# Redistribution of the gate/up weight statistics over the prompt blocks in the weight plan (STAT and STAT_FROM tables)

A Trainium2 kernel in Tile, reviewed for correctness before it was run.

## The reference

~~~python
import jax, jax.numpy as jnp
from jax import lax
import numpy as np
D_MODEL = 1024
BATCH = 1
SEQ = 2048
DEPTH = 1
DEC_BATCH = 1
DEC_SEQ = 64
PAST_LEN = 4096
CHUNK = 64
D_MIX = D_MODEL
D_DELTA = D_MIX // 2
D_POOL = D_MIX - D_DELTA
N_DHEADS = 4
HEAD_DIM = D_DELTA // N_DHEADS
D_QKV = 3 * D_DELTA
CONV_W = 4
POOL_WINDOWS = (2, 4, 8, 16)
N_POOL_GROUPS = len(POOL_WINDOWS)
POOL_GROUP = D_POOL // N_POOL_GROUPS
POOL_HIST = max(POOL_WINDOWS) - 1
D_IN = D_QKV + D_DELTA + 2 * N_DHEADS + D_POOL
D_FF = -(-8 * D_MODEL // (3 * 256)) * 256
EPS = 1e-6
kernel_name = "hybrid_gdn_pool_stream_step"
def rmsnorm(x, w):
    xf = x.astype(jnp.float32)
    y = xf * lax.rsqrt(jnp.mean(xf * xf, axis=-1, keepdims=True) + EPS)
    return (y * w.astype(jnp.float32)).astype(x.dtype)
def l2norm(x):
    return x * lax.rsqrt(jnp.sum(x * x, axis=-1, keepdims=True) + EPS)
def causal_short_conv(u, prev, w):
    L = u.shape[1]
    ext = jnp.concatenate([prev.astype(u.dtype), u], axis=1)
    out = ext[:, 0:L] * w[0]
    for j in range(1, CONV_W):
        out = out + ext[:, j:j + L] * w[j]
    return jax.nn.silu(out), ext[:, -(CONV_W - 1):]
def gated_delta_chunked(q, k, v, g, beta, s0, chunk):
    B, H, L, dk = q.shape
    n = L // chunk
    r = lambda t: t.reshape(B, H, n, chunk, *t.shape[3:])
    q, k, v, g, beta = r(q), r(k), r(v), r(g), r(beta)
    G = jnp.cumsum(g, axis=-1)
    idx = jnp.arange(chunk)
    lower_incl = idx[:, None] >= idx[None, :]
    lower_strict = idx[:, None] > idx[None, :]
    gamma = jnp.exp(jnp.where(lower_incl, G[..., :, None] - G[..., None, :], -jnp.inf))
    kb = k * beta[..., None]
    Lm = jnp.where(lower_strict, jnp.einsum('bhncd,bhnsd->bhncs', kb, k) * gamma, 0.0)
    eye = jnp.eye(chunk, dtype=jnp.float32)
    T = lax.linalg.triangular_solve(eye + Lm, jnp.broadcast_to(eye, Lm.shape),
                                    left_side=True, lower=True)
    u = jnp.einsum('bhncs,bhnsv->bhncv', T, v * beta[..., None])
    w = jnp.einsum('bhncs,bhnsk->bhnck', T, kb * jnp.exp(G)[..., None])
    qk = jnp.einsum('bhncd,bhnsd->bhncs', q, k) * gamma
    q_dec = q * jnp.exp(G)[..., None]
    k_tail = k * jnp.exp(G[..., -1:] - G)[..., None]
    d_last = jnp.exp(G[..., -1])
    mv = lambda t: jnp.moveaxis(t, 2, 0)
    def step(S, xs):
        u_c, w_c, qk_c, qd_c, kt_c, dl_c = xs
        v_new = u_c - jnp.einsum('bhck,bhkv->bhcv', w_c, S)
        o_c = jnp.einsum('bhck,bhkv->bhcv', qd_c, S) + jnp.einsum('bhcs,bhsv->bhcv', qk_c, v_new)
        S = S * dl_c[..., None, None] + jnp.einsum('bhck,bhcv->bhkv', kt_c, v_new)
        return S, o_c
    S, o = lax.scan(step, s0, (mv(u), mv(w), mv(qk), mv(q_dec), mv(k_tail), mv(d_last)))
    o = jnp.moveaxis(o, 0, 2).reshape(B, H, L, v.shape[-1])
    return o, S
def multiscale_pool(u, prev, pos0, pool_w, pool_scale):
    B, L, _ = u.shape
    ext = jnp.concatenate([prev.astype(u.dtype), u], axis=1)
    extf = ext.astype(jnp.float32)
    cs = jnp.concatenate([jnp.zeros((B, 1, D_POOL), jnp.float32), jnp.cumsum(extf, axis=1)], axis=1)
    pos = pos0 + jnp.arange(L)
    outs = []
    for gi, win in enumerate(POOL_WINDOWS):
        sl = slice(gi * POOL_GROUP, (gi + 1) * POOL_GROUP)
        s = cs[:, POOL_HIST + 1:POOL_HIST + 1 + L, sl] - cs[:, POOL_HIST + 1 - win:POOL_HIST + 1 - win + L, sl]
        cnt = jnp.minimum(win, pos + 1).astype(jnp.float32)
        outs.append(s / cnt[None, :, None] - extf[:, POOL_HIST:, sl])
    d = jnp.stack(outs, axis=2)
    y = jnp.einsum('blgc,gcd->blgd', d, pool_w.astype(jnp.float32)).reshape(B, L, D_POOL)
    y = y * pool_scale.astype(jnp.float32)
    return y.astype(u.dtype), ext[:, -POOL_HIST:]
def hybrid_layer(x, conv_prev, s_prev, pool_prev, pos0, chunk, norm1_w, w_in, conv_w, a_log,
                 dt_bias, onorm_w, pool_w, pool_scale, w_out, norm2_w, w_gate, w_up, w_down):
    B, L, _ = x.shape
    h = rmsnorm(x, norm1_w)
    proj = h @ w_in
    o1 = D_QKV
    o2 = o1 + D_DELTA
    o3 = o2 + N_DHEADS
    o4 = o3 + N_DHEADS
    qkv_pre, z, a, b, u_pool = proj[..., :o1], proj[..., o1:o2], proj[..., o2:o3], proj[..., o3:o4], proj[..., o4:]
    qkv, conv_new = causal_short_conv(qkv_pre, conv_prev, conv_w)
    qkv = qkv.astype(jnp.float32).reshape(B, L, 3, N_DHEADS, HEAD_DIM).transpose(2, 0, 3, 1, 4)
    q = l2norm(qkv[0]) * (HEAD_DIM ** -0.5)
    k = l2norm(qkv[1])
    v = qkv[2]
    g = -jnp.exp(a_log.astype(jnp.float32)) * jax.nn.softplus(a.astype(jnp.float32) + dt_bias.astype(jnp.float32))
    beta = jax.nn.sigmoid(b.astype(jnp.float32))
    o, s_new = gated_delta_chunked(q, k, v, g.transpose(0, 2, 1), beta.transpose(0, 2, 1),
                                   s_prev.astype(jnp.float32), chunk)
    o = o.transpose(0, 2, 1, 3)
    o = rmsnorm(o, onorm_w) * jax.nn.silu(z.astype(jnp.float32).reshape(B, L, N_DHEADS, HEAD_DIM))
    o_delta = o.reshape(B, L, D_DELTA).astype(x.dtype)
    o_pool, pool_new = multiscale_pool(u_pool, pool_prev, pos0, pool_w, pool_scale)
    x = x + jnp.concatenate([o_delta, o_pool], axis=-1) @ w_out
    h = rmsnorm(x, norm2_w)
    x = x + (jax.nn.silu(h @ w_gate) * (h @ w_up)) @ w_down
    return x, conv_new, s_new.astype(x.dtype), pool_new
def setup_inputs(seed: int = 0) -> dict:
    key = jax.random.key(seed)
    ks = jax.random.split(key, 24)
    nrm = lambda k, shape, s: jax.random.normal(k, shape, jnp.float32) * s
    dt = jnp.exp(jax.random.uniform(ks[8], (DEPTH, N_DHEADS), jnp.float32, np.log(1e-3), np.log(0.1)))
    return {
        "x_prompt": nrm(ks[0], (BATCH, SEQ, D_MODEL), 1.0),
        "x_sample": nrm(ks[1], (DEC_BATCH, DEC_SEQ, D_MODEL), 1.0),
        "state_conv": nrm(ks[2], (DEPTH, DEC_BATCH, CONV_W - 1, D_QKV), 1.0),
        "state_delta": nrm(ks[3], (DEPTH, DEC_BATCH, N_DHEADS, HEAD_DIM, HEAD_DIM), 0.3),
        "state_pool": nrm(ks[4], (DEPTH, DEC_BATCH, POOL_HIST, D_POOL), 1.0),
        "norm1_w": 1.0 + nrm(ks[5], (DEPTH, D_MODEL), 0.05),
        "w_in": nrm(ks[6], (DEPTH, D_MODEL, D_IN), D_MODEL ** -0.5),
        "conv_w": nrm(ks[7], (DEPTH, CONV_W, D_QKV), CONV_W ** -0.5),
        "a_log": jnp.log(jax.random.uniform(ks[9], (DEPTH, N_DHEADS), jnp.float32, 1.0, 16.0)),
        "dt_bias": dt + jnp.log(-jnp.expm1(-dt)),
        "onorm_w": 1.0 + nrm(ks[10], (DEPTH, HEAD_DIM), 0.05),
        "pool_w": nrm(ks[11], (DEPTH, N_POOL_GROUPS, POOL_GROUP, POOL_GROUP), POOL_GROUP ** -0.5),
        "pool_scale": 1.0 + nrm(ks[12], (DEPTH, D_POOL), 0.1),
        "w_out": nrm(ks[13], (DEPTH, D_MIX, D_MODEL), D_MIX ** -0.5),
        "norm2_w": 1.0 + nrm(ks[14], (DEPTH, D_MODEL), 0.05),
        "w_gate": nrm(ks[15], (DEPTH, D_MODEL, D_FF), D_MODEL ** -0.5),
        "w_up": nrm(ks[16], (DEPTH, D_MODEL, D_FF), D_MODEL ** -0.5),
        "w_down": nrm(ks[17], (DEPTH, D_FF, D_MODEL), D_FF ** -0.5),
        "normf_w": 1.0 + nrm(ks[18], (D_MODEL,), 0.05),
    }
def reference(x_prompt, x_sample, state_conv, state_delta, state_pool, norm1_w, w_in, conv_w, a_log,
              dt_bias, onorm_w, pool_w, pool_scale, w_out, norm2_w, w_gate, w_up, w_down, normf_w):
    bp = x_prompt.shape[0]
    dec_len = x_sample.shape[1]
    hp, hs = x_prompt, x_sample
    cp, sp, pp, cs, ss, ps = [], [], [], [], [], []
    for l in range(DEPTH):
        lw = (norm1_w[l], w_in[l], conv_w[l], a_log[l], dt_bias[l], onorm_w[l], pool_w[l],
              pool_scale[l], w_out[l], norm2_w[l], w_gate[l], w_up[l], w_down[l])
        zc = jnp.zeros((bp, CONV_W - 1, D_QKV), x_prompt.dtype)
        zs = jnp.zeros((bp, N_DHEADS, HEAD_DIM, HEAD_DIM), jnp.float32)
        zp = jnp.zeros((bp, POOL_HIST, D_POOL), x_prompt.dtype)
        hp, c1, s1, p1 = hybrid_layer(hp, zc, zs, zp, 0, CHUNK, *lw)
        hs, c2, s2, p2 = hybrid_layer(hs, state_conv[l], state_delta[l], state_pool[l], PAST_LEN, dec_len, *lw)
        cp.append(c1); sp.append(s1); pp.append(p1)
        cs.append(c2); ss.append(s2); ps.append(p2)
    y_prompt = rmsnorm(hp, normf_w)
    y_sample = rmsnorm(hs, normf_w)
    return (y_prompt, y_sample, jnp.stack(cp), jnp.stack(sp), jnp.stack(pp),
            jnp.stack(cs), jnp.stack(ss), jnp.stack(ps))
_drawn_inputs = setup_inputs
def setup_inputs(seed=0):
    import zlib
    import numpy as np
    out = dict(_drawn_inputs(seed))
    spreads = {}
    factors = {'onorm_w': 2.68}
    for name, (base, spread) in spreads.items():
        noise = np.random.default_rng([zlib.crc32(name.encode()), seed]).standard_normal(out[name].shape)
        drawn = base * np.exp(spread * noise) if base else spread * noise
        out[name] = __import__('jax').numpy.asarray(drawn.astype(out[name].dtype))
    for name, factor in factors.items():
        out[name] = (out[name] * factor).astype(out[name].dtype)
    return out
~~~

## The kernel before

This version passed the check below.

Parts that the change does not touch are left out, as marked.

~~~python
import collections
import copy
import heapq
from contextlib import ExitStack
import concourse.bass as bass
import concourse.tile as tile
from concourse import mybir
from concourse._compat import with_exitstack
F16 = mybir.dt.float16
BF16 = mybir.dt.bfloat16
F32 = mybir.dt.float32
F32R = mybir.dt.float32r
I32 = mybir.dt.int32
AF = mybir.ActivationFunctionType
ALU = mybir.AluOpType
AX = mybir.AxisListType
PSUM = bass.MemoryType.PSUM
DRAM = bass.MemoryType.DRAM
P = 128
D = 1024
KT = D // P
SEQ = 2048
DEC = 64
NTOK = SEQ + DEC
C = 128
NF = 22
EPS = 1e-6
NH = 4
WIN = (2, 4, 8, 16)
HP = 15
PB = (512, 512, 512, 512)
NB = tuple(n + (DEC if j == 0 else 0) for j, n in enumerate(PB))
T0 = tuple(sum(NB[:j]) for j in range(len(NB)))
NBLK = len(PB)
MB = max(NB)
SO = PB[0] + 3
PSO = PB[0] + HP
# ... lines 38 to 40 left out
YX = PB[0] + 3 + DEC
PX = PB[0] + 2 * HP + DEC
SUBS2 = ((0, N2), (N2, N2))
FGROUPS = (4, 4, 4, 4, 4, 2)
PLAIN = ((0, 5), (1, 5))
FW = ("11", "S1", "S2", "12", "S3", "S4", "22")
FH = ("11", "T1", "T2", "21", "T3", "22", "T4")
OUT_AFTER = 1
class Op:
    __slots__ = ("eng", "call", "rank", "occ", "lat", "ldw", "preds", "reads", "succs", "left", "ready", "start", "order", "size", "tiles", "store", "port", "kind", "took", "due")
class Machine:
    SYNC = {"tensor": 0.055, "vector": 0.033, "scalar": 0.033, "gpsimd": 0.08, "sync": 0.028}
    OWN = {"vector": 0.035, "scalar": 0.033, "gpsimd": 0.1}
# ... lines 54 to 64 left out
    def span(ap):
# ... lines 66 to 69 left out
        if ap.space == DRAM:
            W = t.shape[-1]
# ... lines 72 to 75 left out
        W = pat[0][0]
        row, lo = divmod(off, W)
        runs, n = [0], 1
        for st, c in sorted(((st, c) for st, c in pat[1:] if c > 1 and st)):
            if st <= n:
                n = (c - 1) * st + n
            else:
                runs = [r + i * st for r in runs for i in range(c)]
        return t.name, row, row + pat[0][1], tuple(((lo + r) * size, (lo + r + n) * size) for r in runs)
    def note(self, eng, name, args, kw):
        op = Op()
# ... lines 87 to 171 left out
    STATE = "tiles", "slots", "queue", "parked", "later", "early", "free", "last", "at", "busy", "wire", "gone"
# ... lines 173 to 345 left out
class Pool:
    def __init__(self, machine, pool, early=False, behind=False):
        self.machine, self.pool, self.early, self.behind = machine, pool, early, behind
    def tile(self, shape, dtype, tag, name=None, bufs=1):
        t = self.pool.tile(shape, dtype, tag=tag, name=name, bufs=bufs)
        self.machine.tile(t.tensor.name, (id(self.pool), tag), bufs, self.early, self.behind)
        return t
@with_exitstack
def hybrid_kernel(ctx, tc, a, o):
# ... lines 355 to 411 left out
    def pool(name, where=ctx, early=False, behind=False, **kw):
        return Pool(machine, where.enter_context(tc.tile_pool(name=name, bufs=1, **kw)), early, behind)
    cpool, wpool, opool = pool("cpool"), pool("wpool"), pool("opool")
    dpool = ctx.enter_context(tc.tile_pool(name="dpool", bufs=1, space=DRAM))
# ... lines 416 to 420 left out
    x2d = dpool.tile([KT, P, NTOK], F32, tag="x2d", name="x2d")
    wpd = dpool.tile([KT, P, 512], F32, tag="wpd", name="wpd")
    od = dpool.tile([KT, P, PB[-2]], F32, tag="od", name="od")
    wsd = {"win": dpool.tile([21, 2, P, 1024], F32, tag="wnd", name="wnd"),
           "wout": dpool.tile([KT, 2, P, 1024], F32, tag="wod", name="wod")}
    gsd = {nm: dpool.tile([NF, P, 1024], F16, tag=f"g{nm}", name=f"g{nm}") for nm in KEEP}
    hpd = dpool.tile([NB2, 7, 4, P, N2], F32, tag="hpd", name="hpd")
    def psmm(name):
# ... lines 429 to 431 left out
        return psp.tile([P, 512], F32, tag=tag, name=name, bufs=n)
    psg = psmm
    def bank(i, name):
        return psp.tile([P, 512], F32, tag=f"b{i}", name=name, bufs=1)
    x0 = [opool.tile([P, 4, NB[0]], F32, tag="op", name=f"x0_{i}", bufs=2) for i in range(2)]
    S0 = (0, NB[0] // 2), (NB[0] // 2, NB[0] // 2)
    CW = a["consts"].shape[1]
    consts = cp1.tile([P, CW], F32, tag="consts", name="consts")
    ones = cpool.tile([P, P], F32, tag="ones", name="ones")
# ... lines 441 to 444 left out
    onesr = cpool.tile([P, P], F32R, tag="onesr", name="onesr")
    nc.vector.tensor_copy(onesr, ones)
    epsc = cpool.tile([P, 1], F32, tag="epsc", name="epsc")
    nc.vector.memset(epsc, EPS)
    onec = cpool.tile([P, 1], F32, tag="onec", name="onec")
    nc.vector.memset(onec, 1.0)
    qeps = cpool.tile([P, 1], F32, tag="qeps", name="qeps")
    nc.vector.memset(qeps, P * EPS * EPS)
    nw = cpool.tile([P, 3 * KT], F32, tag="nw", name="nw")
    nc.sync.dma_start(out=nw, in_=a["nw"])
    wst = cpool.tile([P, 2 * NF + 1], F32, tag="wst", name="wst")
    wsc = cpool.tile([P, 8], F32, tag="wsc", name="wsc")
# ... lines 457 to 462 left out
    for j in range(NBLK):
        win = [("win", m) for m in range(21)]
        at = 5 + 4 * OUT_AFTER
        if j < NBLK - 1:
# ... lines 467 to 471 left out
            for i, x in enumerate(row):
                made.append(x)
                for f in STAT.get(j, ()):
                    if i == max(STAT_FROM[j], size * (f - STAT[j][0] + 1) // (len(STAT[j]) + 1)):
                        made.append(("sum", f))
            row = made + [("scale",)] * (j == max(STAT))
            plan += row
        else:
# ... lines 480 to 507 left out
    def wtiles(nm, second=False):
        pool, x = (wq["pool"], "2") if second else (wpool, "")
        at = state["at"]
        return (lambda: pool.tile([P, 512], F32, tag="wraw" + x, name=f"wr{nm}_{at}", bufs=3 if second else 4),
                lambda: pool.tile([P, 2, 512], F32R, tag="wsp" + x, name=f"ws{nm}_{at}", bufs=4))
# ... lines 513 to 597 left out
    def split_early(f):
# ... lines 599 to 602 left out
        for nm, at, x, y, op in (("22", "22", None, None, None), ("S1", "22", "21", "22", ALU.add), ("11", "11", None, None, None),
# ... lines 604 to 607 left out
            t = gp.tile([P, 2, 512], F16, tag="wpre", name=f"we{nm}_{f}", bufs=2)
# ... lines 609 to 701 left out
    def stream_x(src, nm, t0, tag="xs"):
        def get(k, lo, n):
            t = wpool.tile([P, 512], F32, tag=tag, name=f"{nm}{k}_{t0 + lo}", bufs=XBUFS[tag])
# ... lines 705 to 707 left out
    def rstd_pe(tag, r, src, subs, pool, ttag, tbufs):
        for lo, n in subs:
            rs = r[:, lo : lo + n]
            ps = psg(f"rp{tag}{lo}")
            for k in range(KT):
                sq = pool.tile([P, n], F32, tag=ttag, name=f"sq{k}{tag}{lo}", bufs=tbufs)
# ... lines 714 to 723 left out
    def rstd(tag, r, src, subs, pool, ttag, tbufs):
        for lo, n in subs:
            rs = r[:, lo : lo + n]
            for k in range(KT):
# ... lines 728 to 730 left out
                else:
                    sq = pool.tile([P, n], F32, tag=ttag, name=f"sq{k}{tag}{lo}", bufs=tbufs)
# ... lines 733 to 737 left out
            colsum(ps[:, :n], rs, *(pool.tile([P, n], F32R, tag=ttag, name=f"{i}{tag}{lo}", bufs=tbufs) for i in ("hi", "lo")))
# ... lines 739 to 744 left out
    def norm_stats(B):
        if B.j == 1:
            B.r = wpool.tile([P, 512], F32, tag="xc", name="rn1", bufs=XBUFS["xc"])
        else:
            B.r = cpool.tile([P, TB2], F32, tag="r", name=f"rn{B.j}")
# ... lines 750 to 754 left out
    def norm_apply(B):
        hh = [bp.tile([P, 4, 2, MB], F32R, tag=f"h{i}", name=f"h{i}_{B.j}") for i in range(2)]
# ... lines 757 to 806 left out
    B = Block(0)
# ... lines 808 to 825 left out
    coef = cp1.tile([64, 1], F32, tag="coef", name="coef")
    act(coef, alog, AF.Exp)
    ts(coef, coef, -1.0, None, ALU.mult)
    selp = cp1.tile([P, 4, 1], F32R, tag="selp", name="selp")
    nc.vector.tensor_copy(selp, names["sel"].unsqueeze(2))
    seln = cp1.tile([P, 4, 1], F32R, tag="seln", name="seln")
    ts(seln, names["sel"].unsqueeze(2), -1.0, None, ALU.mult)
    chist = cp1.tile([P, 12, 3], F32, tag="chist", name="chist")
    nc.vector.memset(chist, 0.0)
    phist = cp1.tile([P, 4, HP], F32, tag="phist", name="phist")
    nc.vector.memset(phist, 0.0)
    Sp = cp1.tile([P, NH, P], F32, tag="Sp", name="Sp")
# ... lines 838 to 845 left out
    class Front:
# ... lines 847 to 863 left out
        def rowmm(self, ps, start):
            G = self.B.Ghl
# ... lines 866 to 872 left out
        def negmm(self, ps):
            G = self.B.Ghl
# ... lines 875 to 877 left out
        def all(self):
            tag, chunk = self.tag, self.chunk
            two = lambda ps: ps[:, : 2 * C].rearrange("p (c n) -> p c n", n=C)
            gt = lambda shape, dt, t, bufs, n="": gp.tile(shape, dt, tag=t, name=f"{t.split('_')[0]}{n}_{tag}", bufs=bufs)
# ... lines 882 to 901 left out
            EG = lev(F32, "F", "e")
            act(EG, two(gb), AF.Exp)
            EL = self.EL = gt([P, NH if self.h is None else 2, 1], F32, "EL", NOUT)
# ... lines 905 to 919 left out
            U = lev(F32, "Gst")
# ... lines 921 to 931 left out
            TV = None
# ... lines 933 to 935 left out
            for l in range(nlev):
# ... lines 937 to 941 left out
                if l == 0:
                    idb = bc(id16, 2, C)
                    TV = lev(F16, "TV", "", [P, 2, 2, C])
# ... lines 945 to 960 left out
            T, V = TV[:, 0], TV[:, 1]
# ... lines 962 to 967 left out
            F = lev(F32, "F")
# ... lines 969 to 976 left out
            FV = lev(F16, "Yt", "g")
# ... lines 978 to 980 left out
            X = self.X = gt([P, 2, C], F32, "X", NX)
# ... lines 982 to 994 left out
    class Head:
# ... lines 996 to 1003 left out
        def norm(self, W, po, qsq):
            osq = gp.tile([P, 512], F32, tag="osq", name=f"osq_{self.tag}", bufs=2)
# ... lines 1006 to 1011 left out
            else:
                colsum(ps[:, :W], osq[:, :W], *(gp.tile([P, 512], F32R, tag="osh", name=f"os{i}_{self.tag}", bufs=2)[:, :W] for i in "hl"))
# ... lines 1014 to 1018 left out
        def squares(self, W):
            qsq = gp.tile([P, 512], F32, tag="osq", name=f"qsq_{self.tag}", bufs=2)
# ... lines 1021 to 1026 left out
        def prompt(self):
            tag, h, B = self.tag, self.h, self.B
            S = Sp[:, h, :]
            po = bank("o", f"po_{tag}")
            qsq = self.squares(512)
            for f in self.f:
                yield lambda: f.done
                for c in range(2):
                    pk = bank("k", f"pk{c}_{f.tag}")
                    mm(pk[:, :P], f.chunk(1, c), S, start=True, stop=True)
                    rhs = gp.tile([P, P], F32, tag="rhs", name=f"rhs{c}_{f.tag}", bufs=2)
# ... lines 1038 to 1040 left out
                    vn = gp.tile([P, P], F32, tag="vn", name=f"vn{c}_{f.tag}", bufs=2)
# ... lines 1042 to 1056 left out
        def sample(self):
# ... lines 1058 to 1061 left out
            vnm = gp.tile([P, PX], F32, tag="ext", name=f"vnm_{tag}", bufs=4)[:, :512].rearrange(
# ... lines 1063 to 1066 left out
            rhs = [gp.tile([P, P], F32, tag="rhs", name=f"rhs{c}_{tag}", bufs=2) for c in range(2)]
# ... lines 1068 to 1089 left out
    def rows(B, pab):
        j, YW, nch = B.j, B.YW, B.nch
        Ghl = B.Ghl = gp.tile([P, SO + P], F32R, tag="Ghl", name=f"Ghl{j}", bufs=2)
        EC = B.EC = gp.tile([P, 4, 12], F32, tag="EC", name=f"EC{j}", bufs=2)
        xr = gp.tile([64, YX], F32, tag="w2", name=f"xr{j}", bufs=2)
        er = gp.tile([64, YX], F32, tag="w2", name=f"er{j}", bufs=2)
# ... lines 1096 to 1108 left out
        Rt = gp.tile([P, SO + P], F32, tag="w2", name=f"Rt{j}", bufs=2)
# ... lines 1110 to 1127 left out
        NG = B.NG = gp.tile([P, 4, NH], F32, tag="NG", name=f"NG{j}", bufs=2)
        act(NG[:, :nch], pcs[:, :, :NH], AF.Copy, scale=-1.0)
        if B.dec:
            ECs = B.ECs = cp1.tile([P, 3, 2], F32, tag="ECs", name="ECs")
# ... lines 1132 to 1137 left out
    stash = [wpool.tile([P, 512], F32, tag="xc", name=f"st{i}", bufs=XBUFS["xc"]).rearrange("p (i n) -> p i n", i=2) for i in range(2)]
    def silu(Yt, nm):
        E = gp.tile([P, SO + P], F32, tag="w2", name=f"E{nm}", bufs=2)[:, : Yt.shape[1]]
# ... lines 1141 to 1144 left out
    def head_project(B, h, first=None):
# ... lines 1146 to 1148 left out
        Yqk = gp.tile([P, 2, 512], F32, tag="Yqk", name=f"Yqk{j}_{h}", bufs=NY)
        Yvz = gp.tile([P, 2, 512], F32, tag="Yvz", name=f"Yvz{j}_{h}", bufs=NY)
# ... lines 1151 to 1153 left out
        for i in range(3):
            m = 4 * i + h
            ext = gp.tile([P, PX], F32, tag="ext", name=f"ext{j}_{m}", bufs=4)
# ... lines 1157 to 1180 left out
    def pool_group(B, g, pp):
        j, PW, win = B.j, B.PW, WIN[g]
        pe = gp.tile([P, PX], F32, tag="ext", name=f"pe{j}_{g}", bufs=4)
# ... lines 1184 to 1192 left out
        while step < win:
            nx = gp.tile([P, PX], F32, tag="pw", name=f"pw{j}_{g}_{step}", bufs=2)
# ... lines 1195 to 1198 left out
        dd = gp.tile([P, PX], F32, tag="pw", name=f"pd{j}_{g}", bufs=2)
# ... lines 1200 to 1210 left out
    def fold_pool():
        for g in range(4):
            ts(poolw[:, g, :], poolw[:, g, :], psc[:, g : g + 1], None, ALU.mult)
            for i in range(2):
                t = wpool.tile([P, 512], F32, tag="xs", name=f"fw{g}_{i}", bufs=XBUFS["xs"])
# ... lines 1216 to 1224 left out
    def new_o(B, pool=None, tag="op", bufs=2):
        four = [(pool or opool).tile([P, 4, 2, MB], F32R, tag=tag or f"h{1 - k}", name=f"op{k}_{B.j}", bufs=bufs) for k in range(2)]
# ... lines 1227 to 1248 left out
    def stats2(b, pool, tag, tbufs):
        r = cpool.tile([P, TB2], F32, tag="r", name=f"r{b}")
# ... lines 1251 to 1260 left out
        def new(nm, k):
            return wpool.tile([P, 512], F32, tag="xs", name=f"x{nm}{k}_{b}", bufs=XBUFS["xs"])[:, :N2]
# ... lines 1263 to 1288 left out
    for j in range(NBLK):
# ... lines 1290 to 1297 left out
        if j == 0:
            nc.sync.dma_start(out=consts[:, SOON:], in_=a["consts"][:, SOON:])
            lm_f = gp.tile([P, 2, 512], F32, tag="Yqk", name="lm_f", bufs=NY).rearrange("p i (l n) -> p (i l) n", n=P)
            nc.sync.dma_start(out=lm_f, in_=a["lmask"])
            lmask = cp1.tile([P, 7, P], F16, tag="lmask", name="lmask")
            ts(lmask, lm_f[:, :7], 1.0 / FS, None, ALU.mult)
            negm = cp1.tile([P, P], BF16, tag="negm", name="negm")
            nc.vector.tensor_copy(negm, lm_f[:, 7])
            negm2 = cp1.tile([P, P], BF16, tag="negm2", name="negm2")
            nc.vector.tensor_copy(negm2, lm_f[:, 7])
            nc.vector.memset(negm2[:DEC, DEC:], -1e30)
            id16 = cp1.tile([P, P], F16, tag="id16", name="id16")
            nc.vector.tensor_copy(id16, ident)
            idfs = cp1.tile([P, P], F16, tag="idfs", name="idfs")
            ts(idfs, ident, FS, None, ALU.mult)
            idbf = cp1.tile([P, P], BF16, tag="idbf", name="idbf")
# ... lines 1314 to 1342 left out
    def load_h(b, names):
        for nm in names:
            for k in range(4):
                t = hq[nm][k]
                raw = wpool.tile([P, 512], F32, tag="xs", name=f"xh{nm}{k}_{b}", bufs=XBUFS["xs"])[:, :N2]
# ... lines 1348 to 1354 left out
    for k in (4, 5, 6, 7, 0, 1, 2, 3):
        t = wpool.tile([P, 512], F32, tag="xc", name=f"od{k}", bufs=XBUFS["xc"])
# ... lines 1357 to 1361 left out
    hA = [bp.tile([P, 6, 2, N2], F16, tag=f"h{i}", name=f"hA{i}") for i in range(2)]
    for i in range(12):
        hq.setdefault(FH[i // 4], []).append(hA[i // 6][:, i % 6])
    Chain(load_h(0, FH[:3]))
    drain(lambda: all(g.done for g in B.heads) and all(c.done for c in B.pools))
    out_proj(B)
    drain()
    for nm, t in (("cprompt", chist), ("pprompt", phist), ("csamp", schist), ("psamp", sphist)):
        nc.sync.dma_start(out=o[nm].rearrange("m p t -> p m t"), in_=t)
    for nm, t in (("dprompt", Sp), ("dsamp", Ss)):
        nc.sync.dma_start(out=o[nm].rearrange("h k v -> k h v"), in_=t)
    p1.close()
    f2 = pool("f2", behind=True)
    wq["pool"] = f2
    banks += [("mm", PSM), ("bk", 1), ("mm", PSM), ("bo", 1), ("mm", PSM)] + [(f"b{i}", 1) for i in range(NLEV)]
    for nm in FH[3:]:
        t = f2.tile([P, 4, 2, N2], F16, tag=f"h{nm}", name=f"hB{nm}")
        hq[nm] = [t[:, k] for k in range(4)]
    fill = Chain(load_h(0, FH[3:]))
    weights_ahead()
    def new_y(b):
        ys = [f2.tile([P, 2, N2], F32, tag=f"y{m}", name=f"y{m}_{b}") for m in range(KT)]
        for m, y in enumerate(ys):
            nc.sync.dma_start(out=y, in_=x2d[m, :, b * TB2 : (b + 1) * TB2].rearrange("p (s n) -> p s n", n=N2))
        return ys
    def final_norm(b, ys):
        for i in range(2):
            rf = cpool.tile([P, TB2], F32, tag="r", name=f"rf{b}_{i}")
            src = lambda k, *_: ys[k][:, i]
            yield from rstd(f"nf{b}_{i}_", rf, src, [(0, N2)], f2, "t", TB)
            for k in range(KT):
                put_y(b, ys, k, i, rf)
                yield LAT_STAT
    def put_y(b, ys, k, i, rf):
        y = ys[k][:, i]
        lo = b * TB2 + i * N2
        stt(y, y, nfw[:, k : k + 1], rf[:, :N2], ALU.mult, ALU.mult)
        nc.sync.dma_start(out=o["yT"][k, :, lo : lo + N2], in_=y)
    def last_norm(b, ys, i, done):
        rf = tmp(f"rf{b}_{i}")
        for k in range(KT):
            yield lambda: len(done) > k
            yield 0.8
            sq = rf if k == 0 else tmp(f"sq{k}nf{b}_{i}")
            act(sq, ys[k][:, i], AF.Square)
            if 0 < k < KT - 1:
                tt(out=rf, in0=rf, in1=sq, op=ALU.add)
        if i == 0:
            yield 1.5
        ps = psg(f"rpnf{b}_{i}")[:, :N2]
        mm(ps, ones, rf, start=True, stop=False)
        mm(ps, ones, sq, start=False, stop=True)
        act(rf, ps, AF.Ln, bias=epsc, scale=1.0 / D)
        act(rf, rf, AF.Exp, scale=-0.5)
        for k in range(KT):
            put_y(b, ys, k, i, rf)
            if i == 0:
                yield LAT_STAT
    def tmp(nm):
        return f2.tile([P, N2], F32, tag="t", name=nm, bufs=TB)
    def hurry(what, *args):
        machine.boost = HURRY
        what(*args)
        machine.boost = 0
    def by_half(n):
        return [(k, wi, 0) for k in range(n) for wi in (0, 1)] + [(k, 0, 1) for k in range(n)]
    def gate_up(b, f):
        w = weights("gu", f)
        tag = f"{b}_{f}"
        raw = f2.tile([P, 2, N2], F32, tag="hr", name=f"hr{tag}", bufs=3)
        def add(ps, nw, nh, first=False):
            for n, (i, wi, ai) in enumerate(by_half(4)):
                mm(ps, w[nw][:, wi, i * P : (i + 1) * P], hq[nh][i][:, ai, :], start=first and n == 0, stop=n == 11,
                   skip_group_check=not first)
                if n % 3 == 2:
                    pump()
        def sigmoid(e, x):
            act(e, x, AF.Exp, scale=minus)
            act(e, e, AF.Ln, bias=onec)
            act(e, e, AF.Exp, scale=-1.0)
        def finish(i, g, u):
            e = raw[:, i]
            stt(e, g, back, e, ALU.mult, ALU.mult)
            stt(e, u, back, e, ALU.mult, ALU.mult)
        x, y, z = (psg(f"p{i}_{tag}")[:, :N2] for i in "xyz")
        add(x, "11", "11", True)
        hurry(nc.scalar.copy, g1 := tmp(f"g1_{tag}"), x)
        add(y, "S1", "T1", True)
        hurry(nc.scalar.copy, u2 := tmp(f"u2_{tag}"), y)
        add(x, "S2", "T2")
        hurry(nc.scalar.copy, g2 := tmp(f"g2_{tag}"), x)
        add(z, "12", "21", True)
        hurry(tt, g1, z, g1, ALU.add)
        sigmoid(raw[:, 0], g1)
        add(x, "S3", "T3")
        hurry(tt, u2, x, u2, ALU.add)
        add(y, "S4", "22")
        hurry(tt, g2, y, g2, ALU.add)
        sigmoid(raw[:, 1], g2)
        finish(1, g2, u2)
        add(x, "22", "T4")
        finish(0, g1, x)
        return raw
    def down(b, gi, h3, ys, which, done):
        f0, G = groups[gi]
        for m in range(KT):
            w = weights("dn", m, f0, G)
            for i in which:
                ps = psmm(f"d{b}_{gi}_{m}_{i}")
                hs = list(zip(fpos[G], h3))
                for q, (k, wi, ai) in enumerate(by_half(G)):
                    c, t = hs[k]
                    mm(ps[:, :N2], w[:, wi, c * P : (c + 1) * P], t[:, ai, i * N2 : (i + 1) * N2],
                       start=q == 0, stop=q == 3 * G - 1)
                    if q % 3 == 2:
                        pump()
                y = ys[m][:, i]
                hurry(tt, y, y, ps[:, :N2], ALU.add)
            done.append(m)
    def factors(b, f, u, v):
        t = opool.tile([P, 13, N2], F32R, tag="op", name=f"hq{b}_{f}", bufs=2)
        low = f2.tile([P, N2], F32R, tag="h7", name=f"h7{b}_{f}", bufs=2)
        t = {nm: (t[:, 2 * i], t[:, 2 * i + 1] if i < 6 else low) for i, nm in enumerate(FH)}
        def split(nm, x):
            hi, lo = t[nm]
            nc.scalar.copy(hi, x)
            tt(lo, x, hi.bitcast(F32), ALU.subtract)
        gt = tt
        t3, t2, t4 = (tmp(f"q{i}{b}_{f}") for i in (3, 2, 4))
        for nm, x in (("11", u[:, 0]), ("21", v[:, 0]), ("22", v[:, 1])):
            split(nm, x)
        gt(out=t3, in0=v[:, 1], in1=u[:, 1], op=ALU.subtract)
        gt(out=u[:, 1], in0=u[:, 1], in1=u[:, 0], op=ALU.subtract)
        gt(out=t2, in0=v[:, 1], in1=u[:, 1], op=ALU.subtract)
        gt(out=t4, in0=v[:, 0], in1=t2, op=ALU.subtract)
        for nm, x in (("T1", u[:, 1]), ("T2", t2), ("T3", t3), ("T4", t4)):
            split(nm, x)
        return t
    def down_strassen(b, gi, hs, ys):
        f0, G = groups[gi]
        for m in range(KT // 2):
            w = weights("ds", m, f0, G)
            x, y, z = (psmm(f"d{i}{b}_{gi}_{m}")[:, :N2] for i in "xyz")
            for ps, nw, nh, j, i in ((x, "11", "11", 0, 0), (y, "S1", "T1", 1, 1), (z, "12", "21", 0, 0), (x, "S2", "T2", 0, 1),
                                     (y, "S4", "22", 0, 1), (x, "S3", "T3", 1, 1), (x, "22", "T4", 1, 0)):
                first = nw in ("11", "S1", "12")
                for q, (k, wi, ai) in enumerate(by_half(len(hs))):
                    mm(ps, w[nw][:, wi, k * P : (k + 1) * P], hs[k][nh][ai], start=first and q == 0,
                       stop=q == 3 * len(hs) - 1, skip_group_check=not first)
                    if q % 3 == 2:
                        pump()
                out = ys[m + KT // 2 * j][:, i]
                hurry(tt, out, out, ps, ALU.add)
    fpos = {2: (0, 1), 4: (0, 2, 1, 3)}
    h3, ys = {}, {}
    def between(b):
        if b >= 0:
            yield from final_norm(b, ys.pop(b))
        ys[b + 1] = new_y(b + 1)
        if b + 2 < NB2:
            yield from stats2(b + 2, f2, "t", TB)
    for op in order:
        b = op[1]
        if op[0] == "gu":
            f = op[2]
            if f == 0:
                fill.finish()
            if op == ("gu", 0, 2):
                nxt = Chain(between(-1))
            h3[f] = gate_up(b, f)
            gi = max(g for g, (f0, G) in enumerate(groups) if f0 <= f)
            if plain(b, gi):
                if f == groups[gi][0] or f == groups[gi][0] + 2:
                    two = opool.tile([P, 2, 2, TB2], F32R, tag="op", name=f"h3l{f}_{b}", bufs=2)
                for i in range(2):
                    split(two[:, f % 2], slice(i * N2, (i + 1) * N2), h3[f][:, i])
                h3[f] = two[:, f % 2]
            elif f % 2:
                h3[f] = factors(b, f, h3.pop(f - 1), h3[f])
            if f == NF - 1 and b + 1 < NB2:
                nxt.finish()
                fill = Chain(load_h(b + 1, FH))
        else:
            f0, G = groups[op[2]]
            while b not in ys:
                nxt.step()
            hs = [h3.pop(f0 + i) for i in range(G) if f0 + i in h3]
            if not plain(b, op[2]):
                down_strassen(b, op[2], hs, ys[b])
            for which in halves(b, op[2]) if plain(b, op[2]) else ():
                done = []
                if which != (0, 1):
                    Chain(last_norm(b, ys[b], *which, done))
                down(b, op[2], hs, ys[b], which, done)
            if op[2] == len(groups) - 1 and b + 1 < NB2:
                nxt = Chain(between(b))
    drain()
    machine.issue()
AHEAD = 3
PRE = {2: (2, 5, 8, 11, 14, 17), 3: (4, 9, 20)}
STAT = {1: tuple(range(22))}
STAT_FROM = {1: 0}
WARM = 19
PSM = 3
BOOST = 100000
HOLD = 0.6, 3.0
BACKLOG, IDLE, AHEAD_OPS = 4.0, 0.0, 400
SOON_US = 40.0
PLAYS = 2
MARGIN = {"tensor": 0.5, "vector": 0.1, "scalar": 0.1, "gpsimd": 0.1, "sync": 2.0}
NY, NLEV, NOUT, NX = 3, 3, 3, 2
XBUFS = {"xs": 4, "xc": 3}
FS = 256.0
LAT_A = 1.5
LAT_D = 1.5
LAT_F = 1.2
LAT_TV = 2.0
LAT_G = 4.53
LAT_SILU = 7.08
LAT_STAT = 1.63
LAT_APPLY = 1.69
TB = 7
LATER = 1
HURRY = 400
KEEP = ("11", "S1", "S2", "12", "S3", "S4", "22")
HOT_ROWS = BOOST
LAT_LOAD = 0.6
WAIT_STAT = 8.46
CONSTS = (("convw", 48), ("onw", 1), ("sgn", 1), ("dtb", 1), ("alog", 1), ("sel12", 12), ("sel", 4), ("sconv", 36),
          ("ident", 128), ("psc", 4), ("pcnt", 64), ("poolw", 512), ("spool", 60), ("sdelta", 512))
SOON = 104
def _layout(inp):
    import numpy as np
    g = {k: np.asarray(v) for k, v in inp.items()}
    f32 = np.float32
    r = {}
    xp, xs = g["x_prompt"][0], g["x_sample"][0]
    xa = np.concatenate([xp[: PB[0]], xs, xp[PB[0] :]], axis=0)
    r["xT"] = xa.T.reshape(KT, P, NTOK)
    col = lambda w: w.reshape(-1, P).T
    r["nw"] = np.concatenate([col(g["norm1_w"][0]), col(g["norm2_w"][0]), col(g["normf_w"])], axis=1)
    w = g["w_in"][0]
    def tiles(w):
        K, M = w.shape
        return w.reshape(K // P, P, M // P, P).transpose(2, 1, 0, 3).reshape(M // P, P, K)
    ab = np.zeros((D, 64), f32)
    ab[:, 0:4] = w[:, 2048:2052]
    ab[:, 32:36] = w[:, 2052:2056]
    r["wab"] = ab.reshape(KT, P, 64).transpose(1, 0, 2).reshape(P, KT * 64)
    cols = [np.concatenate([ab, ab], axis=1)]
    for h in range(NH):
        for i in range(4):
            cols.append(w[:, (4 * i + h) * P : (4 * i + h + 1) * P])
    cols.append(w[:, 2056:])
    r["win"] = tiles(np.concatenate(cols, axis=1))
    r["wout"] = tiles(g["w_out"][0])
    r["wg"], r["wu"] = tiles(g["w_gate"][0]), tiles(g["w_up"][0])
    wd, f0, rows = g["w_down"][0].reshape(NF, P, D), 0, []
    for G in FGROUPS:
        rows += [f0 + i for i in (*range(0, G, 2), *range(1, G, 2))]
        f0 += G
    r["wd"] = tiles(wd[rows].reshape(NF * P, D))
    c = {}
    c["convw"] = g["conv_w"][0].reshape(4, 12, P).transpose(2, 1, 0)
    c["onw"] = g["onorm_w"][0].reshape(P, 1)
    c["psc"] = col(g["pool_scale"][0])
    c["poolw"] = g["pool_w"][0].transpose(2, 0, 1)
    c["alog"] = np.zeros((P, 1), f32)
    c["alog"][0:4, 0] = g["a_log"][0]
    c["dtb"] = np.zeros((P, 1), f32)
    c["dtb"][0:4, 0] = g["dt_bias"][0]
    c["sconv"] = g["state_conv"][0, 0].T.reshape(12, P, 3).transpose(1, 0, 2)
    c["spool"] = g["state_pool"][0, 0].T.reshape(4, P, HP).transpose(1, 0, 2)
    c["sdelta"] = g["state_delta"][0, 0].transpose(1, 0, 2)
    c["sgn"] = np.ones((P, 1), f32)
    c["sgn"][32:64] = c["sgn"][96:] = -1.0
    c["ident"] = np.eye(P, dtype=f32)
    i = np.arange(P)
    lm = np.zeros((P, 8, P), f32)
    for l in range(7):
        s = 1 << l
        lm[:, l, :] = (i[:, None] // (2 * s) == i[None] // (2 * s)) & (i[:, None] // s < i[None] // s)
    lm[:, 7, :] = np.where(i[None] >= i[:, None], 0.0, -1e30)
    r["lmask"] = lm
    z = np.zeros((P, 12), f32)
    for t in range(3):
        for h in range(4):
            z[32 * t + h, 4 * t + h] = 1.0
    c["sel12"] = z
    z = np.zeros((P, 4), f32)
    for h in range(4):
        z[h, h] = 1.0
        z[32 + h, h] = 1.0
    c["sel"] = z
    z = np.zeros((P, 4, 16), f32)
    for gi, win in enumerate(WIN):
        z[:, gi, :] = 1.0 / np.minimum(win, np.arange(16) + 1)
    c["pcnt"] = z
    r["consts"] = np.concatenate([c[nm].reshape(P, w).astype(f32) for nm, w in CONSTS], axis=1)
    return {k: np.ascontiguousarray(v) for k, v in r.items()}
_OUTS = {
    "yT": (KT, P, NTOK),
    "cprompt": (12, P, 3), "dprompt": (4, P, P), "pprompt": (4, P, HP),
    "csamp": (12, P, 3), "dsamp": (4, P, P), "psamp": (4, P, HP),
}
def kernel(**inputs):
    import numpy as np
    import concourse.bacc as bacc
    from concourse.bass_utils import run_bass_kernel_spmd as run
    nc = bacc.Bacc("TRN2", target_bir_lowering=False, num_devices=1, dynamic_dma_scratch_size=1024)
    lay = _layout(inputs)
    arrays, a, o = {}, {}, {}
    for name, v in lay.items():
        arrays[f"in_{name}_dram"] = v
        a[name] = nc.dram_tensor(f"in_{name}_dram", v.shape, mybir.dt.from_np(v.dtype), kind="ExternalInput").ap()
    for name, shape in _OUTS.items():
        o[name] = nc.dram_tensor(f"out_{name}_dram", shape, F32, kind="ExternalOutput").ap()
    with tile.TileContext(nc) as tc:
        hybrid_kernel(tc, a, o)
    res = run(nc, [arrays], core_ids=[0]).results[0]
    got = {name: res[f"out_{name}_dram"] for name in _OUTS}
    ya = got["yT"].reshape(D, NTOK).T
    yp = np.ascontiguousarray(np.concatenate([ya[: PB[0]], ya[PB[0] + DEC :]], axis=0))[None]
    ys = np.ascontiguousarray(ya[PB[0] : PB[0] + DEC])[None]
    rows = lambda t, n: np.ascontiguousarray(t.transpose(2, 0, 1).reshape(n, -1))[None, None]
    return (yp, ys, rows(got["cprompt"], 3), got["dprompt"][None, None], rows(got["pprompt"], HP),
            rows(got["csamp"], 3), got["dsamp"][None, None], rows(got["psamp"], HP))
~~~

## The change

The feed-forward weights need one scale, drawn from statistics of all 22 gate/up column tiles, before their early split begins in block 2. The plan gathered all 22 in block 1. This version gathers the first four late in block 0 and leaves the other eighteen to block 1, so that block 1 carries less weight traffic and less reduction work. The scale step stays at the end of block 1.

~~~diff
--- before.py
+++ after.py
@@ -1558,10 +1558,10 @@
     drain()
     machine.issue()
 AHEAD = 3
 PRE = {2: (2, 5, 8, 11, 14, 17), 3: (4, 9, 20)}
-STAT = {1: tuple(range(22))}
-STAT_FROM = {1: 0}
+STAT = {0: tuple(range(4)), 1: tuple(range(4, 22))}
+STAT_FROM = {0: 24, 1: 0}
 WARM = 19
 PSM = 3
 BOOST = 100000
 HOLD = 0.6, 3.0
~~~

## The check

The check is the build for the chip, then a run in the instruction-level simulator with its race detector on. The run must end, and the outputs must be finite and agree with the reference within bounds. The ways it can end:

A. it passes
B. a data race: two accesses to the same memory (SBUF, PSUM or DRAM) that nothing orders, a PSUM bank conflict among them
C. a semaphore race: a wait that different increments can meet, or an increment or clear that is not ordered with a wait and can change what the wait sees
D. deadlock or hang: instructions wait on each other for ever, whether the build finds the cycle, the simulator stops, or the run times out
E. NaN or inf turns up in an output or on the way
F. wrong values: finite, but they differ from the reference by more than the check allows
G. a read of memory that was never written or still holds another tile's data, or an access out of bounds
H. the build refuses the kernel: no space, an operand or instruction that the hardware rules do not allow, or a check of the builder such as low-precision accumulation
I. the chip stops the program with an error

## The review, before the run

The edit changes two tables. No tile, tag, buffer count, PSUM bank or instruction form changes in the code shown. The risk is whether each `("sum", f)` is still planned once, before `("scale",)`.

**Coverage of f.** `STAT` now gives 0..3 to block 0 and 4..21 to block 1, which is 22 indices with no overlap. The offset `f - STAT[j][0] + 1` runs 1..4 in block 0 and 1..18 in block 1, so starting at 4 is handled.

**Block 1 positions.** `STAT_FROM[1]` is 0, so the position is `size * n // 19` for n = 1..18. With 21 `win` items and 8 `wout` items, size is 29 and the positions run from 1 to 27, inside the row. With size 21 they run from 1 to 19. All eighteen are emitted either way. Safe.

**Block 0 positions: the place of least trust.** The test is `i == max(STAT_FROM[j], size * n // 5)` with `STAT_FROM[0]` = 24. Provided size is the length of the row, for 25 to 30 entries all four sums fall at i = 24. A row of 21 or 24 entries never reaches i = 24, and the four sums would vanish with no message from this loop.

The lines that build the row are left out. Twenty-one `win` items are certain. Whether block 0 also carries eight `wout` items or others is not visible. `at = 5 + 4 * OUT_AFTER` = 9 suggests that an output projection sits among the `win` items. If that projection belongs to the previous block, block 0 has none and the row is too short. If the row holds this block's `wout` together with the next block's first `win` items, it has 29 entries and 24 is valid.

If the sums vanished, the statistics of f = 0..3 in `wst` (`[P, 2 * NF + 1]`) would have no writer. With two columns per f, that is 8 of 44. Unless a left-out line fills `wst`, the scale would read never-written SBUF, which the simulator holds as NaN. The NaN would then pass through `wsc` into the gate/up products and `yT`. The choice of 24, inside a 29-entry row and outside a 21-entry one, reads as picked against a known length, but this is not proved.

**Order of scale and use.** `[("scale",)] * (j == max(STAT))` still fires at j = 1, since max(STAT) is 1. It follows every sum of blocks 0 and 1 in the plan. `PRE` starts at block 2, so the early splits still come after the scale. Safe.

**Buffers.** `wst` is in `cpool` with one buffer and is not recycled. By its shape each f has its own columns, and Tile orders the write-to-read dependency on the scale. Gate and up weights are kernel inputs, so reading them in block 0 depends on nothing computed.

**Slots and deadlock.** Sums in block 0 compete for weight staging such as `wsp` (4 slots) with the `win` splits. Tags and counts are unchanged. The same kind of op already ran amid block 1's weights. The Machine orders ops with its own slot model before issue, so a new deadlock is unlikely.

**Races and semaphores.** All synchronisation is generated by Tile, and the change adds no manual one. Moving ops between blocks leaves their dependencies tracked.

**Space and numerics.** No tile is declared anew, so capacity is unchanged. The same 22 statistics feed the scale in the same columns, so the values should be identical if all are emitted. If `wst` were prefilled and four were missing, the scale would be slightly off and probably harmless.

Chances: A 0.53, B 0.02, C 0.01, D 0.04, E 0.19, F 0.05, G 0.12, H 0.03, I 0.01.

Forecast: A

## The result

The version read memory that it had not written, or went out of bounds.

~~~text
RuntimeError: Attempt to read data for sbuf tensor wst_104 (id: 15) accessed memory that's partially uninitialized
~~~

## The repair

A later version passed the same check. Against the failing version:

~~~diff
--- before.py
+++ after.py
@@ -1552,21 +1552,21 @@
                 done = []
                 if which != (0, 1):
                     Chain(last_norm(b, ys[b], *which, done))
                 down(b, op[2], hs, ys[b], which, done)
             if op[2] == len(groups) - 1 and b + 1 < NB2:
                 nxt = Chain(between(b))
     drain()
     machine.issue()
 AHEAD = 3
-PRE = {2: (2, 5, 8, 11, 14, 17), 3: (4, 9, 20)}
-STAT = {0: tuple(range(4)), 1: tuple(range(4, 22))}
-STAT_FROM = {0: 24, 1: 0}
+PRE = {2: (), 3: (2, 6, 10, 14, 18)}
+STAT = {1: tuple(range(16)), 2: tuple(range(16, 22))}
+STAT_FROM = {1: 0, 2: 0}
 WARM = 19
 PSM = 3
 BOOST = 100000
 HOLD = 0.6, 3.0
 BACKLOG, IDLE, AHEAD_OPS = 4.0, 0.0, 400
 SOON_US = 40.0
 PLAYS = 2
 MARGIN = {"tensor": 0.5, "vector": 0.1, "scalar": 0.1, "gpsimd": 0.1, "sync": 2.0}
 NY, NLEV, NOUT, NX = 3, 3, 3, 2
~~~

## Why

The fault is the pair `STAT = {0: tuple(range(4)), 1: tuple(range(4, 22))}` and `STAT_FROM = {0: 24, 1: 0}`, read by a loop with an equality test. In the printed code a sum is planned only at `if i == max(STAT_FROM[j], size * (f - STAT[j][0] + 1) // (len(STAT[j]) + 1)):`. If no `i` in the row equals that number, the sum is dropped and nothing is raised.

In block 1, `STAT_FROM` is 0. The positions are `size * n // 19` for n = 1..18, always below `size`. If `size` is the row's length, all eighteen sums are planned whatever that length is. On that condition only block 0 can lose sums.

In block 0 the floor of 24 decides. With a row of 21 entries the quotients are 4, 8, 12 and 16. The floor lifts all four to 24, while `i` stops at 20. The sums of f = 0..3 are then never planned.

`("scale",)` is still appended at `j == max(STAT)`, which is 1. It would then reduce `wst` with four indices missing. If each f has two of the columns of `[P, 2 * NF + 1]`, eight columns had no writer. That fits "partially uninitialized" in the tool's message on `wst_104`.

The lines that build the row are left out, so its length is inferred. Visible lines point to 21. `at = 5 + 4 * OUT_AFTER` is 9. `_layout` orders the `win` tiles as one ab tile, four per head, then the pool tiles, so index 9 falls after two heads. The output projection contracts over all four heads and the pool, so one placed there must belong to an earlier block. Block 0 has no earlier block. The last block's own `out_proj(B)` stands after the loop, which agrees. With 29 entries, index 24 would exist and all four sums would be planned.

In the repair, `STAT = {1: tuple(range(16)), 2: tuple(range(16, 22))}` and `STAT_FROM = {1: 0, 2: 0}` remove the fault. Block 0 has no statistics any more and neither floor is positive. The positions are `size * n // 17` for n = 1..16 and `size * n // 7` for n = 1..6, all inside the row if `size` is its length. All 22 sums get a place, so this cures the missing writes and does not merely silence the check.

The `PRE` line does not write `wst`. It goes with the move of the scale: `max(STAT)` is now 2, so the scale ends block 2. Early splits listed for block 2 would stand before it if they are part of that block's row, and `2: ()` removes them. Whether they would fail if kept is not run. The new list for block 3 has nothing to do with the message.

A smaller repair would keep the failing split and set `STAT_FROM = {0: 0, 1: 0}`. With 21 entries the four sums would fall at 4, 8, 12 and 16. This is not run.

The evidence does not settle the row's length, which columns were unwritten, or which instruction made the read. Another user of `STAT` in the left-out lines is not excluded.

## On a chip

By the code, harm is possible: the scale would be drawn in part from whatever bytes lay in the unwritten columns of `wst`, and it enters the feed-forward path, so the result could be wrong without an error. Nothing shown says what unwritten SBUF holds on the chip, so the size of the damage is open.

## The review in hindsight

The review found the probable cause and its consequence: "A row of 21 or 24 entries never reaches i = 24, and the four sums would vanish with no message from this loop." It then forecast A. The step that went wrong is "The choice of 24, inside a 29-entry row and outside a 21-entry one, reads as picked against a known length". That took the look of a number as evidence for a length it had just called invisible.

Visible code could have tipped the balance. The review computed `at` as 9 and noted that the projection might belong to the previous block. It did not go on to the tile order in `_layout`, by which index 9 comes after only two heads, too early for a block's own projection. The call `out_proj(B)` after the loop says the same. Both favour a 21-entry row for block 0.

Between the failing letters, it put 0.19 on E and 0.12 on G for one mechanism. In this run the never-written bytes were reported at the read itself, with no NaN reported in `yT`, so G was the better letter for that mechanism. Its checks of coverage and of block 1's positions hold.

## What to carry to other kernels

When a plan places work with an equality test on a loop index, compute the target for each row and compare it with that row's own length; a target past the end drops the work in silence. Check the first row by itself, since work carried over from an earlier block is absent there. Full coverage in the table does not prove that every entry is emitted. A consumer that reads a whole tile turns one dropped writer into an uninitialised read where nothing else has written those bytes.
